# A change to a kernel

A Trainium2 kernel in raw Bass. Each change is traced through the code before it is run; then its result is given, and at the end why.

## The inputs

From the reference program:

~~~python
D_MODEL = 1024
BATCH = 1
SEQ = 256
DEPTH = 1
SSM_EXPAND = 2
D_INNER = SSM_EXPAND * D_MODEL
SSM_HEAD_DIM = 64
SSM_HEADS = D_INNER // SSM_HEAD_DIM
SSM_GROUPS = 4
SSM_STATE = 128
SSM_CONV = 4
SSM_CHUNK = 128
D_CONV = D_INNER + 2 * SSM_GROUPS * SSM_STATE
ATT_HEADS = 16
ATT_HEAD_DIM = 64
ATT_KV_GROUPS = 4
ATT_HPG = ATT_HEADS // ATT_KV_GROUPS
ATT_WIDTH = ATT_HEADS * ATT_HEAD_DIM
KV_WIDTH = ATT_KV_GROUPS * ATT_HEAD_DIM
CMP_BLOCK = 32
CMP_STRIDE = 16
CMP_HIDDEN = 256
SLC_BLOCK = 64
SLC_TOPK = 16
WINDOW = 512
ATT_Q_BLOCK = 64
FORCE_BONUS = 1000.0
N_BRANCH = 2
EPS = 1e-6
NEG_INF = -1e30
IN_SIZES = (D_INNER, D_CONV, SSM_HEADS, ATT_WIDTH, 6 * KV_WIDTH, 3 * ATT_HEADS, ATT_WIDTH, N_BRANCH * D_MODEL)
IN_SPLITS = tuple(int(v) for v in np.cumsum(IN_SIZES)[:-1])
IN_TOTAL = int(sum(IN_SIZES))
kernel_name = 'hybrid_ssd_nsa_griffin_block'
_drawn_inputs = setup_inputs
def setup_inputs(seed: int = 0) -> dict:
    key = jax.random.key(seed)
    ks = jax.random.split(key, 24)
    nl = DEPTH
    def nrm(k, shape, sd):
        return jax.random.normal(k, shape, jnp.float32) * sd
    dt0 = jnp.exp(jax.random.uniform(ks[9], (nl, SSM_HEADS), jnp.float32, math.log(1e-3), math.log(1e-1)))
    fan_cmp = CMP_BLOCK * ATT_HEAD_DIM
    return {
        'x': nrm(ks[0], (BATCH, SEQ, D_MODEL), 1.0),
        'c': nrm(ks[1], (BATCH, D_MODEL), 1.0),
        'w_ada': nrm(ks[2], (nl, D_MODEL, 3 * D_MODEL), 0.5 * D_MODEL ** -0.5),
        'b_ada': nrm(ks[3], (nl, 3 * D_MODEL), 0.01),
        'g_pre': 1.0 + nrm(ks[4], (nl, D_MODEL), 0.05),
        'g_post': 1.0 + nrm(ks[5], (nl, D_MODEL), 0.05),
        'w_in': nrm(ks[6], (nl, D_MODEL, IN_TOTAL), D_MODEL ** -0.5),
        'conv_w': nrm(ks[7], (nl, SSM_CONV, D_CONV), SSM_CONV ** -0.5),
        'conv_b': nrm(ks[8], (nl, D_CONV), 0.01),
        'dt_bias': dt0 + jnp.log(-jnp.expm1(-dt0)),
        'a_log': jnp.log(jax.random.uniform(ks[10], (nl, SSM_HEADS), jnp.float32, 1.0, 16.0)),
        'd_skip': 1.0 + nrm(ks[11], (nl, SSM_HEADS), 0.1),
        'g_ssm_norm': 1.0 + nrm(ks[12], (nl, D_INNER), 0.05),
        'w_ssm_out': nrm(ks[13], (nl, D_INNER, D_MODEL), D_INNER ** -0.5),
        'cmp_pos_k': nrm(ks[14], (nl, CMP_BLOCK, ATT_HEAD_DIM), 0.1),
        'cmp_w1_k': nrm(ks[15], (nl, fan_cmp, CMP_HIDDEN), fan_cmp ** -0.5),
        'cmp_w2_k': nrm(ks[16], (nl, CMP_HIDDEN, ATT_HEAD_DIM), CMP_HIDDEN ** -0.5),
        'cmp_pos_v': nrm(ks[17], (nl, CMP_BLOCK, ATT_HEAD_DIM), 0.1),
        'cmp_w1_v': nrm(ks[18], (nl, fan_cmp, CMP_HIDDEN), fan_cmp ** -0.5),
        'cmp_w2_v': nrm(ks[19], (nl, CMP_HIDDEN, ATT_HEAD_DIM), CMP_HIDDEN ** -0.5),
        'w_nsa_out': nrm(ks[20], (nl, ATT_WIDTH, D_MODEL), ATT_WIDTH ** -0.5),
        'w_out': nrm(ks[21], (nl, D_MODEL, D_MODEL), D_MODEL ** -0.5),
    }
def setup_inputs(seed=0):
    import zlib
    import numpy as np
    out = dict(_drawn_inputs(seed))
    spreads = {}
    factors = {'b_ada': 4.38,
     'conv_b': 8.0,
     'd_skip': 2.923,
     'g_ssm_norm': 2.891,
     'cmp_pos_k': 64.0,
     'cmp_pos_v': 6.157,
     'cmp_w1_k': 5.192,
     'cmp_w2_k': 5.071}
    for name, (base, spread) in spreads.items():
        noise = np.random.default_rng([zlib.crc32(name.encode()), seed]).standard_normal(out[name].shape)
        drawn = base * np.exp(spread * noise) if base else spread * noise
        out[name] = jnp.asarray(drawn.astype(out[name].dtype))
    for name, factor in factors.items():
        out[name] = (out[name] * factor).astype(out[name].dtype)
    return out
~~~

## The kernel

This version passes the check below. Parts that the changes do not touch are left out, as marked.

~~~python
import math
import numpy as np
import concourse.bass as bass
from concourse import mybir
P = 128
SEQ, D_MODEL = 256, 1024
D_INNER, SSM_HEADS, HEAD_DIM, SSM_GROUPS, STATE, CHUNK = 2048, 32, 64, 4, 128, 128
ATT_HEADS, KV_GROUPS, HPG = 16, 4, 4
CMP_BLOCK, CMP_STRIDE, CMP_HIDDEN = 32, 16, 256
N_CMP = (SEQ - CMP_BLOCK) // CMP_STRIDE + 1
EPS = 1e-6
NEG = -1e30
KT = D_MODEL // P
# ... lines 14 to 29 left out
def weight_units():
    units = [("dtg", 0, 0)]
    units += [("b", j, 0) for j in range(4)] + [("c", j, 0) for j in range(4)]
# ... lines 33 to 44 stand in the diff
    return units
UNITS = weight_units()
# ... lines 47 to 49 left out
def schedule():
    after = {}
# ... lines 52 to 59 stand in the diff
        b = 17 + 8 * g
        put(b, ("xt", (g, 0)))
# ... lines 62 to 68 left out
        put(b + 9, ("ssq", g))
        for j in range(TPG + 2):
# ... lines 71 to 99 stand in the diff
    steps = []
    for u in range(len(UNITS)):
# ... lines 102 to 110 left out
SPLIT_IDX, NATIVE_IDX, TILE_IDX = {}, {}, {}
for _u, (_kind, _j, _part) in enumerate(UNITS):
    if _kind in NATIVE:
        NATIVE_IDX[_u] = len(NATIVE_IDX)
    else:
        SPLIT_IDX[_u] = len(SPLIT_IDX)
# ... lines 117 to 123 stand in the diff
    HAPPENS[_s] = _seen.get(_s[0], 0)
# ... lines 125 to 142 left out
    elif _kind in ("z", "za", "w1k", "w1v"):
# ... lines 144 to 156 left out
for _name, _n in (("ident", P), ("ones", P), ("tri", P), ("tri_strict", P), ("mask_sl", P), ("mask_qk", P),
# ... lines 158 to 163 stand in the diff
    ALU, ACT, AX = mybir.AluOpType, mybir.ActivationFunctionType, mybir.AxisListType
    cursor = [(nc.sbuf_base + 63) // 64 * 64]
    def place(name, shape, dt, at=None):
        size = (int(np.prod(shape[1:])) * (2 if dt == bf16 else 4) + 63) // 64 * 64
        off = cursor[0] if at is None else at
        if at is None:
            cursor[0] += size
        return nc.alloc_sbuf_tensor_at(name, shape, dt, offset=off)
# ... lines 172 to 174 left out
    RAW = place("w_raw", [P, RAW_SLOTS, 1024], f32)
# ... lines 176 to 182 left out
    CW = place("conv_half", [P, 120], f32)
    MOD = place("mod", [P, 16], f32)
    AB = place("ada_scale", [P, 16], f32)
    GG = place("gate_times_g", [P, 2, 8], f32)
    GATE = place("att_gate", [P, 2, ATT_HEADS, 3], f32)
    SM = place("softmax_small", [P, 2, 4, 4], f32)
    ys_at = cursor[0]
    F0 = place("dt_gate_T", [P, SEQ], f32)
    DTT = place("dt_gate_tok", [P, 2, P], f32)
    DT = place("dt", [P, 2, SSM_HEADS], f32)
    DTW = place("dt_work", [P, 6, 2, SSM_HEADS], f32)
    ADT4 = place("adt4", [P, 2, 4, SSM_HEADS], f32)
# ... lines 195 to 199 left out
    AEX = place("exp_a_log", [P, SSM_HEADS], f32)
# ... lines 201 to 213 left out
    over_at = cursor[0]
    kb = 1024
    assert over_at + 48 * kb <= 229344, over_at
    ADA = place("w_ada_shift_scale", [P, KT, 2048], f32, at=z_at)
# ... lines 218 to 224 stand in the diff
    BTOK = place("b_tok", [P, 4, STATE], f32, at=q_at + 16 * kb)
# ... lines 226 to 242 left out
    TH = place("tanh_tmp", [P, 2, SEQ], f32, at=over_at + 44 * kb)
    HIDK = place("hid_k_T", [P, 2, 60], f32, at=over_at + 46 * kb)
# ... lines 245 to 267 stand in the diff
    def par(name, lo=0, hi=None):
        a, b = PAR[name]
        return PR[:, a + lo:(b if hi is None else a + hi)]
# ... lines 271 to 274 left out
    SB = [nc.alloc_psum_tensor(f"score{i}", [P, 512], f32) for i in range(2)]
    TB = [nc.alloc_psum_tensor(f"small{i}", [P, 512], f32) for i in range(2)]
    YB = [nc.alloc_psum_tensor(f"y{i}", [P, 512], f32) for i in range(2)]
    sems = {}
    def sem(name):
        if name not in sems:
            sems[name] = nc.alloc_semaphore(name)
        return sems[name]
    ada_in = [sem(f"ada_in{k}") for k in range(KT)]
    w_in = [sem(f"w_in{r}") for r in range(RAW_SLOTS)]
    par_in_s, cst_in_s, cst2_in_s, x_in, al_in, al2_in, xr_in, out_done = map(
        sem, ("params_in", "consts_in", "consts2_in", "x_in", "alibi_in", "alibi2_in", "xr_in", "out_done"))
    hi_ready, lo_ready, unit_mm, native_mm = map(sem, ("hi_ready", "lo_ready", "unit_mm", "native_mm"))
    g_free, t_full, t_free, s_full, s_free, y_full, y_free = (
# ... lines 289 to 298 stand in the diff
    mm_done = [sem("mm0"), sem("mm1")]
# ... lines 300 to 307 stand in the diff
    def conv_src(kind, j):
# ... lines 309 to 311 left out
    def wait_small_full(eng, key):
        eng.wait_ge(t_full[T_IDX[key] % 2], T_IDX[key] // 2 + 1)
    def wait_small_out(eng, key):
        eng.wait_ge(t_free[T_IDX[key] % 2], T_IDX[key] // 2 + 1)
    def wait_tile_full(eng, tile):
        u = UNITS.index(tile + (LAST_PART.get(tile[0], 0),))
        if u in SPLIT_IDX:
            eng.wait_ge(unit_mm, SPLIT_IDX[u] + 1)
        else:
            eng.wait_ge(native_mm, NATIVE_IDX[u] + 1)
# ... lines 322 to 326 left out
    def wait_tile_out(eng, tile):
        if tile in out_count:
            eng.wait_ge(g_free[TILE_IDX[tile] % 2], out_count[tile])
        else:
            eng.wait_ge(gated, TH_IDX[tile] + 1)
# ... lines 332 to 336 left out
        kind, j, part = UNITS[u]
# ... lines 338 to 352 left out
    with nc.Block() as block:
        @block.sync
        def _(sp):
# ... lines 356 to 366 left out
            for u in range(2, len(UNITS)):
                if u >= RAW_SLOTS:
                    v = u - RAW_SLOTS
                    if v in SPLIT_IDX:
                        sp.wait_ge(lo_ready, SPLIT_IDX[v] + 1)
# ... lines 372 to 389 stand in the diff
            pe.wait_ge(cst_in_s, 16)
            pe.wait_ge(sqx_done, 1)
            for k in range(KT):
                last = nc.tensor.matmul(YB[0][:, 0:SEQ], cst("ones"), SQX[:, k, :], start=(k == 0), stop=(k == KT - 1))
            last.then_inc(ssx_full, 1)
# ... lines 395 to 409 stand in the diff
                    pe.wait_ge(t_free[n % 2], n // 2)
                return TB[n % 2]
            def end_small(ins, key):
                ins.then_inc(t_full[T_IDX[key] % 2], 1)
            tiles = list(TILE_IDX)
            def weight_unit(u):
                kind, j, part = UNITS[u]
                if kind == "ag":
# ... lines 418 to 426 stand in the diff
                bank = GB[tile % 2]
                if part == 0 and tile >= 2:
# ... lines 429 to 468 left out
            for step in STEPS:
# ... lines 470 to 472 left out
                elif what == "dtT":
# ... lines 474 to 476 left out
                    for c in range(2):
                        last = nc.tensor.transpose(bank[:, P * c:P * c + P], F0[:, P * c:P * c + P], ident)
                    end_small(last, key)
# ... lines 480 to 486 stand in the diff
                                         cst("tri"), start=True, stop=True)
                    last = nc.tensor.matmul(bank[:, 256:256 + SSM_HEADS], cst("tri_strict"), ADT4[:, 0, 0, :],
# ... lines 489 to 600 left out
                    wait_tile_out(pe, ("vw" if i else "vs", 0))
                    wait_tile_out(pe, ("vw" if i else "vs", 1))
# ... lines 603 to 607 left out
                elif what == "cs":
                    key = step + (0,)
# ... lines 610 to 615 stand in the diff
                            o = 256 * qt + 16 * h
# ... lines 617 to 660 left out
                elif what == "pv":
                    n = Y_IDX[step]
                    bank = YB[n % 2]
                    if n >= 2:
# ... lines 665 to 671 stand in the diff
                        wait_small_out(pe, ("pt", h, 0))
                        wait_small_out(pe, ("pt", h, 1))
                    nc.tensor.matmul(bank[:, 0:SEQ], VC[:, g, i % 2, :], PCT[:, g, :], start=True, stop=False,
                                     skip_group_check=True)
                    for b in range(2):
                        for kt in range(2):
                            for k in range(2):
                                src = PT[:, k, b, 0:SEQ] if kt == 0 else PT[:, k, b, SEQ:SEQ + P]
# ... lines 680 to 692 stand in the diff
                        wait_y_out(pe, ("pv", 7))
# ... lines 694 to 697 left out
        def _(act):
# ... lines 699 to 710 left out
            def read_out(tile):
                if tile is None:
                    return
# ... lines 714 to 721 stand in the diff
                        act.wait_ge(gated, max(v for k, v in TH_IDX.items() if k[0] in CONV and conv_index(*k) == ci - 2) + 1)
                    nc.scalar.activation(ACC[:, ci % 2, :], bank, ACT.Identity, bias=CW[:, 96 + col:97 + col],
                                         scale=CW[:, 4 * col + 3:4 * col + 4]).then_inc(conv_acc, 1)
# ... lines 725 to 740 left out
                elif kind in ("kc", "vc"):
                    nc.scalar.copy(KVC[:, j + 2 * (kind == "vc"), :], bank).then_inc(g_free[t % 2], 1)
# ... lines 743 to 748 stand in the diff
                        for dup in range(2):
# ... lines 750 to 755 left out
                elif kind == "mg":
                    nc.scalar.activation(MT[:, j, :], bank, ACT.Tanh, scale=0.5).then_inc(g_free[t % 2], 1)
                elif kind == "nsa":
# ... lines 759 to 765 stand in the diff
            act.wait_ge(x_in, 16)
            nc.scalar.activation(SQX[:], XT[:], ACT.Square).then_inc(sqx_done, 1)
            act.wait_ge(par_in_s, 16)
            nc.scalar.activation(AEX[:], par("a_log"), ACT.Exp).then_inc(a_exp, 1)
# ... lines 770 to 779 stand in the diff
            for n in range(1, AHEAD):
                split_hi(n)
            act.wait_ge(cw_ready, 1)
            done = None
            for step in LATE_STEPS:
# ... lines 785 to 787 left out
                release = t_free[T_IDX[key] % 2] if key in T_IDX else None
# ... lines 789 to 795 left out
                elif what == "dtT":
                    wait_small_full(act, key)
                    nc.scalar.copy(DTT[:], bank[:, 0:2 * P].rearrange("p (c f) -> p c f", c=2)).then_inc(release, 1)
# ... lines 799 to 808 stand in the diff
                    nc.scalar.copy(HI4[:], bank[:, 0:2 * P].rearrange("p (c l) -> p c l", c=2)).then_inc(hi4_done, 1)
# ... lines 810 to 841 left out
                elif what == "ynhi":
                    act.wait_ge(ynf_done, i + 1)
                    nc.scalar.copy(YNH[:, i, :], YT[:, i % 2, :]).then_inc(ynh_done, 1)
                elif what == "hidT":
                    wait_small_full(act, key)
# ... lines 847 to 864 stand in the diff
                                              bank[rows, 0:256].rearrange("p (g d) -> p g d", g=KV_GROUPS))
                    last.then_inc(release, 1)
# ... lines 867 to 887 left out
                elif what == "pt":
                    wait_small_full(act, key)
                    if i >= 2:
                        wait_y_full(act, ("pv", i // 2 - 1))
                    nc.scalar.copy(PT[:, i % 2, :, 0:SEQ], bank[:, :].rearrange("p (b q) -> p b q", b=2)).then_inc(release, 1)
# ... lines 893 to 903 stand in the diff
        def _(dve):
            count = [0]
            def link(ins):
                count[0] += 1
                ins.then_inc(dve_seq, 1)
                dve.wait_ge(dve_seq, count[0])
# ... lines 910 to 923 left out
            def read_out(tile):
# ... lines 925 to 929 left out
                if kind in CONV:
                    ci, col = conv_index(kind, j), conv_src(kind, j)
                    dve.wait_ge(conv_acc, ci + 1)
                    for tap in (2, 1, 0):
                        s = 3 - tap
                        ins = nc.vector.scalar_tensor_tensor(ACC[:, ci % 2, s:SEQ], GB[t % 2][:, 0:SEQ - s],
# ... lines 936 to 953 left out
                    gate(tile, HID[0:60, int(kind == "w1v"), :], GB[t % 2][0:60, 0:CMP_HIDDEN], 60)
                elif kind in ("ks", "kw"):
                    br = int(kind == "kw")
                    for half in range(2):
                        for dup in range(2):
                            dve.wait_ge(kh_done, 8 * br + 4 * j + 4)
                            rows = slice(64 * dup, 64 * dup + 64)
# ... lines 961 to 963 left out
                elif kind == "q":
                    for half in range(2):
                        dve.wait_ge(qh_done, 2 * j + 2)
                        last = nc.vector.scalar_tensor_tensor(QS[64:128, 2 * j + half, :], GB[t % 2][64 * half:64 * half + 64, 0:SEQ],
                                                              HEAD_DIM ** -0.5, QS[0:64, 2 * j + half, :], ALU.mult, ALU.subtract)
# ... lines 969 to 974 stand in the diff
                    if j >= 2:
                        dve.wait_ge(ml_done, j - 1)
# ... lines 977 to 986 left out
            nc.vector.tensor_scalar(RX[:, 0, :], YB[0][:, 0:SEQ], 1.0 / D_MODEL, EPS, ALU.mult, ALU.add).then_inc(varx_done, 1)
            dve.wait_ge(rx_done, 1)
# ... lines 989 to 998 stand in the diff
                                        ALU.add).then_inc(h_f32, 1)
# ... lines 1000 to 1007 left out
            for step in LATE_STEPS:
# ... lines 1009 to 1011 left out
                release = t_free[T_IDX[key] % 2] if key in T_IDX else None
                if what == "gemm":
# ... lines 1014 to 1016 left out
# ... lines 1017 to 1045 stand in the diff
                    nc.vector.tensor_tensor(TP[32:64], acs[32:64], HI4[32:64], ALU.subtract).then_inc(cols_ready, 1)
                    nc.vector.tensor_copy(ST[64:96], HI4[64:96]).then_inc(cols_ready, 1)
# ... lines 1048 to 1097 left out
                elif what == "cs":
                    wait_small_full(dve, key)
                    dve.wait_ge(cst2_in_s, 16)
                    sc = bank[:, :].rearrange("p (t h j) -> p t h j", t=2, h=ATT_HEADS)
# ... lines 1102 to 1105 left out
                    nc.vector.tensor_tensor(CSW[:], CSW[:], CSM[:, 0].unsqueeze(3).to_broadcast([P, 2, ATT_HEADS, 16]),
# ... lines 1107 to 1113 stand in the diff
                    valid = cst("valid_c").rearrange("p (t j) -> p t j", t=2).unsqueeze(2).to_broadcast([P, 2, ATT_HEADS, 16])
# ... lines 1115 to 1135 left out
                elif what == "pt":
                    key1 = step + (1,)
# ... lines 1138 to 1145 stand in the diff
                elif what == "pv":
                    n = Y_IDX[step]
                    wait_y_full(dve, step)
                    dve.wait_ge(gated, TH_IDX[("za", i)] + 1)
                    nc.vector.tensor_tensor(ZA[:, i, :], ZA[:, i, :], YB[n % 2][:, 0:SEQ], ALU.mult).then_inc(y_free[n % 2], 1)
# ... lines 1151 to 1178 stand in the diff
            def link(ins):
# ... lines 1180 to 1187 stand in the diff
                pool.wait_ge(consts_made, n + 1)
            pool.wait_ge(cst_in_s, 16)
            pool.wait_ge(cst2_in_s, 16)
            nc.gpsimd.tensor_copy(IDB[:], cst("ident")).then_inc(consts_made, 1)
            nc.gpsimd.tensor_copy(MSL[:], cst("mask_sl")).then_inc(consts_made, 1)
            nc.gpsimd.tensor_copy(MQK[:], cst("mask_qk")).then_inc(consts_made, 1)
            def moving_rows(quad):
                for c in range(2):
                    oh = cst("onehot", 4 * quad, 4 * quad + 4).unsqueeze(2).to_broadcast([P, 4, P])
                    nc.gpsimd.tensor_tensor(MV[:, c, :, :], TP[:, c, :].unsqueeze(1).to_broadcast([P, 4, P]), oh,
                                            ALU.mult).then_inc(mv_done, 1)
# ... lines 1199 to 1205 stand in the diff
                    g = i[0]
# ... lines 1207 to 1221 left out
                elif what == "ea":
                    wait_small_out(pool, key)
                    g = i // 2
                    nc.gpsimd.tensor_tensor(CE[:], EA[:], CTT[:, g, CHUNK:SEQ].unsqueeze(1).to_broadcast([P, 4, P]),
# ... lines 1226 to 1248 stand in the diff
    onehot = (i[:, None] % SSM_HEADS == np.arange(SSM_HEADS)[None, :]).astype(f)
# ... lines 1250 to 1300 left out
    for u, (kind, j, part) in enumerate(UNITS):
        if kind in w1:
# ... lines 1303 to 1338 left out
~~~

## The check

Each version is built for the chip and then run in the instruction-level simulator with its race detector on. The run must end, and the outputs must be finite and agree with the reference within bounds. A version can fail by a data race, a semaphore race, a deadlock, NaN or inf, wrong values, a read of memory that it has not written, or a refusal by the build. The simulator fills memory that was never written with NaN and refuses most reads of bytes that still belong to an earlier tile. The race detector takes semaphore waits and drains, with what follows from them, as order. Queue order serves between TensorE's matmuls and transposes, except in the row-tile case below; on another engine it does not order a compute instruction's write after an earlier compute instruction's read, whatever the distance. It also counts as data races, when nothing orders them, two engines on one PSUM bank and 32-partition quadrant, reads included; two matmuls from different row tiles of one tiling mode into one bank and quadrant; and two Pool instructions in which different Q7 cores both read or both write the same 16 partitions, the cores being counted from each operand's start partition. A wait on an engine's compute instruction covers its earlier compute instructions. Most reads of SBUF or PSUM bytes last written under another tensor's name are refused, padding included.

## Change 1, to the kernel above

~~~diff
--- before.py
+++ after.py
@@ -33,12 +33,13 @@
     for g in range(SSM_GROUPS):
         units += [("x", TPG * g + j, 0) for j in range(TPG)] + [("z", TPG * g + j, 0) for j in range(TPG)]
     units += [("kc", j, 0) for j in range(2)] + [("vc", j, 0) for j in range(2)]
+    units += [("za", j, 0) for j in range(6)]
+    units += [("za", 6, 0), ("ag", 0, 0), ("za", 7, 0), ("ag", 0, 1)]
     units += [("w1k", 0, part) for part in range(4)] + [("w1v", 0, part) for part in range(4)]
-    for kind in ("ks", "vs", "kw", "vw"):
-        units += [(kind, j, 0) for j in range(2)]
-    for j in range(8):
-        units += [("q", j, 0), ("ag", 0, j)]
-    units += [("za", j, 0) for j in range(8)]
+    units += [("q", j, 0) for j in range(8)]
+    for n, kind in enumerate(("ks", "kw", "vs", "vw")):
+        for j in range(2):
+            units += [(kind, j, 0)] + ([("ag", 0, 2 + 2 * n + j)] if n < 3 else [])
     units += [("mg", j, 0) for j in range(16)]
     units += [("ssm", j, part) for j in range(8) for part in range(2)]
     units += [("nsa", j, 0) for j in range(8)] + [("out", j, 0) for j in range(8)]
@@ -52,8 +53,9 @@
     def put(u, *steps):
         after.setdefault(u, []).extend(steps)
     put(2, ("dtT", 0))
-    put(6, ("acs", 0))
-    put(8, ("bt", 0))
+    put(3, ("dtE", 0))
+    put(4, ("dtL", 0))
+    put(8, ("bt", 0), ("acs", 0))
     put(11, ("cb", 0))
     put(12, ("cb", 1))
     for g in range(SSM_GROUPS):
@@ -71,29 +73,31 @@
             for ahead, name in ((2, "ynlo"), (1, "ynhi"), (0, "yn")):
                 if 0 <= j - ahead < TPG:
                     put(b + 11 + j, (name, TPG * g + j - ahead))
-    put(43, ("blk", 0))
-    put(45, ("blk", 1))
-    put(51, ("hidT", 0))
-    put(54, ("hidT", 1))
-    put(55, ("kcp", 0))
-    put(56, ("vcp", 0))
-    put(58, ("vt", 0))
-    put(62, ("vt", 1))
-    za = UNITS.index(("za", 0, 0))
-    put(za, ("agR", 0))
-    put(za + 1, ("agT", 0))
-    put(za + 1, ("cs", 0))
-    put(za + 3, ("cs2", 0))
-    put(za + 5, ("ct", 0))
-    put(za + 6, ("ct", 1))
+    put(47, ("blk", 1))
+    put(48, ("blk", 0))
+    at = UNITS.index
+    put(at(("w1k", 0, 3)) + 2, ("hidT", 0))
+    put(at(("w1v", 0, 3)) + 2, ("hidT", 1))
+    put(at(("w1v", 0, 3)) + 1, ("kcp", 0))
+    put(at(("w1v", 0, 3)) + 4, ("vcp", 0))
+    put(at(("vs", 1, 0)) + 2, ("vt", 0))
+    put(at(("vw", 1, 0)) + 2, ("vt", 1))
+    put(at(("q", 0, 0)) + 1, ("zero", 0))
+    put(at(("ag", 0, 7)), ("agG", 0))
+    put(at(("q", 7, 0)) + 2, ("cs", 0))
+    put(at(("q", 7, 0)) + 4, ("cs2", 0))
+    put(at(("q", 7, 0)) + 6, ("ct", 0))
+    put(at(("q", 7, 0)) + 7, ("ct", 1))
+    t0 = at(("kw", 1, 0)) + 2
     for h in range(ATT_HEADS):
-        put(za + 2 + 2 * h, ("sc", h))
-        put(za + 3 + 2 * h, ("ex", h))
-        put(za + 4 + 2 * h, ("ps", h))
-        put(za + 6 + 2 * h, ("pt", h))
+        put(t0 + 2 * h, ("sc", h))
+        put(t0 + 1 + 2 * h, ("ex", h))
+        put(t0 + 2 + 2 * h, ("ps", h))
+        put(t0 + 4 + 2 * h, ("pt", h))
+    last_h = at(("mg", 15, 0))
     for p in range(ATT_HEADS // 2):
-        put(za + 10 + 4 * p, ("pv", p))
-        put(max(za + 26, za + 11 + 4 * p), ("osp", p))
+        put(t0 + 8 + 4 * p, ("pv", p))
+        put(max(last_h + 3, t0 + 9 + 4 * p), ("osp", p))
     out0 = UNITS.index(("out", 0, 0))
     for m in range(7):
         put(out0 + 1 + m, ("osq", m))
@@ -117,7 +121,7 @@
     if _part == 0 and _kind != "ag":
         TILE_IDX[(_kind, _j)] = len(TILE_IDX)
 SPLIT_UNITS = sorted(SPLIT_IDX)
-T_STEPS = ("dtT", "acs", "bt", "cb", "xt", "ea", "st", "ssq", "hidT", "kcp", "vcp", "vt", "cs", "ct", "pt", "agT")
+T_STEPS = ("dtT", "acs", "bt", "cb", "xt", "ea", "st", "ssq", "hidT", "kcp", "vcp", "vt", "cs", "ct", "pt")
 T_IDX, S_IDX, Y_IDX, HAPPENS = {}, {}, {}, {}
 _seen = {}
 for _s in STEPS:
@@ -158,6 +162,7 @@
                   ("onehot", SSM_HEADS), ("bias_c", 2 * 16 * 16), ("valid_c", 2 * 16)):
     _cst(_name, _n)
 RAW_SLOTS, HI_SLOTS, LO_SLOTS = 4, 4, 4
+FINAL_DVE = 6
 AHEAD = LO_SLOTS - 1
 def build(nc, xT, par_in, cst_in, alibi_q, alibi_k, w_ada1, wpack, out):
     f32, f32r, bf16 = mybir.dt.float32, mybir.dt.float32r, mybir.dt.bfloat16
@@ -218,7 +223,6 @@
     XT = place("x_T", [P, KT, SEQ], f32, at=over_at)
     SQX = place("x_sq", [P, KT, SEQ], f32, at=over_at + 8 * kb)
     RX = place("rstd_x", [P, 2, SEQ], f32, at=over_at + 16 * kb)
-    ROWS = place("ada_rows", [P, 512], f32, at=over_at + 18 * kb)
     XG = place("x_conv_T", [P, 2, TPG, SEQ], f32, at=q_at)
     BTT = place("b_T", [P, 4, SEQ], f32, at=q_at + 8 * kb)
     CTT = place("c_T", [P, 4, SEQ], f32, at=q_at + 12 * kb)
@@ -245,23 +249,22 @@
     KCH = place("k_cmp_hi", [P, KV_GROUPS, 16], f32r, at=over_at + 46 * kb + 512)
     KCL = place("k_cmp_lo", [P, KV_GROUPS, 16], f32r, at=over_at + 46 * kb + 768)
     MT = place("merge_tanh", [P, 16, SEQ], f32, at=over_at)
-    CSW = place("cmp_scores", [P, 2, ATT_HEADS, 16], f32, at=over_at)
-    CSM = place("cmp_small", [P, 3, 2, ATT_HEADS], f32, at=over_at + 2 * kb)
+    CSW = place("cmp_scores", [P, 2, ATT_HEADS, 16], f32, at=ys_at + 4 * kb)
+    CSM = place("cmp_small", [P, 3, 2, ATT_HEADS], f32, at=ys_at + 6 * kb)
     E = place("probs", [P, 2, 2, 384], f32, at=over_at + 16 * kb)
     PT = place("probs_T", [P, 2, 2, 384], f32, at=over_at + 22 * kb)
-    PC = place("cmp_probs", [P, 2, ATT_HEADS, 32], f32, at=over_at + 22 * kb)
+    PC = place("cmp_probs", [P, 2, ATT_HEADS, 32], f32, at=ys_at)
     PCT = place("cmp_probs_T", [P, KV_GROUPS, SEQ], f32, at=over_at + 28 * kb)
     VC = place("v_cmp", [P, KV_GROUPS, 2, P], f32, at=over_at + 32 * kb)
     ALQ = place("alibi_q", [P, ATT_HEADS * SEQ], bf16, at=over_at + 36 * kb)
     ALK = place("alibi_k", [P, 2, SEQ], bf16, at=over_at + 47 * kb)
-    VT = place("v_T", [P, 2, SEQ], f32, at=over_at + 26 * kb)
+    VT = place("v_T", [P, 2, SEQ], f32, at=over_at + 44 * kb)
     OH = place("o_hi", [P, 8, SEQ], f32r, at=h_at)
     OL = place("o_lo", [P, 8, SEQ], f32r, at=h_at + 8 * kb)
     MH = place("merged_hi", [P, 8, SEQ], f32r, at=z_at)
     ML = place("merged_lo", [P, 8, SEQ], f32r, at=z_at + 8 * kb)
     MTMP = place("merge_tmp", [P, 2, 2, SEQ], f32, at=over_at + 16 * kb)
     SQO = place("out_sq", [P, 2, SEQ], f32, at=over_at + 20 * kb)
-    ROWS2 = place("ada_gate_rows", [P, 256], f32, at=over_at + 4 * kb)
     RF = place("rstd_out", [P, 2, SEQ], f32, at=over_at + 24 * kb)
     XR = place("x_residual", [P, 8, SEQ], f32, at=over_at + 28 * kb)
     OUT = place("out_T", [P, 8, SEQ], f32, at=q_at - 8 * kb)
@@ -289,10 +292,10 @@
         [sem(f"{n}{b}") for b in range(2)]
         for n in ("g_free", "t_full", "t_free", "s_full", "s_free", "y_full", "y_free"))
     consts_made, zeros = sem("consts_made"), sem("zeros")
-    cw_ready, sqx_done, ssx_full, varx_done, rx_done, ada_full, rows_done, modT_full, h_f32, h_hi, h_ready = map(
-        sem, ("cw_ready", "sqx", "ssx_full", "varx", "rx", "ada_full", "rows", "modT_full", "h_f32", "h_hi_done", "h_ready"))
-    abs_done, dt_exp, dt_u, dt_ln, a_exp, gate_tanh, adt_done, hi4_done, cols_ready = map(
-        sem, ("abs", "dt_exp", "dt_u", "dt_ln", "a_exp", "gate_tanh", "adt", "hi4", "cols_ready"))
+    cw_ready, sqx_done, ssx_full, varx_done, rx_done, ada_full, h_f32, h_hi, h_ready = map(
+        sem, ("cw_ready", "sqx", "ssx_full", "varx", "rx", "ada_full", "h_f32", "h_hi_done", "h_ready"))
+    abs_done, dt_exp, dt_u, dt_ln, dt_inv, a_exp, gate_tanh, adt_done, hi4_done, cols_ready = map(
+        sem, ("abs", "dt_exp", "dt_u", "dt_ln", "dt_inv", "a_exp", "gate_tanh", "adt", "hi4", "cols_ready"))
     conv_acc, th_full, gated = map(sem, ("conv_acc_s", "th_full", "gated"))
     xds_done, mv_done, ce_done, ypre_done, ysq_done, rn_done, ynf_done, ynh_done, yn_done = map(
         sem, ("xds", "mv", "ce", "ypre", "ysq", "rn", "ynf", "ynh", "yn"))
@@ -300,8 +303,9 @@
     blk_done = [sem("blk0"), sem("blk1")]
     kch_done, kh_done, qh_done, cs_sub, cs_exp, pc_done, max_done, p_done, oh_done, o_split = map(
         sem, ("kch", "kh", "qh", "cs_sub", "cs_exp", "pc", "max", "p", "oh", "o_split"))
-    rows2_done, mf_done, mh_done, ml_done, osq_full, varf_done, rf_done, fin_done = map(
-        sem, ("rows2", "mf", "mh", "ml", "osq_full", "varf", "rf", "fin"))
+    gg_done, mf_done, mh_done, ml_done, osq_full, varf_done, rf_done = map(
+        sem, ("gg", "mf", "mh", "ml", "osq_full", "varf", "rf"))
+    fin_done = [sem("fin_vector"), sem("fin_gpsimd")]
     dve_seq, act_seq, pool_seq = sem("dve_seq"), sem("act_seq"), sem("pool_seq")
     def conv_index(kind, j):
         return {"b": j, "c": 4 + j, "x": 8 + j}[kind]
@@ -372,18 +376,18 @@
                     else:
                         sp.wait_ge(native_mm, NATIVE_IDX[v] + 1)
                 sp.dma_start(RAW[:, u % RAW_SLOTS, :], wpack[u]).then_inc(w_in[u % RAW_SLOTS], 16)
-                if u == UNITS.index(("q", 0, 0)):
+                if u == UNITS.index(("ks", 0, 0)):
                     wait_small_full(sp, ("vcp", 0, 0))
-                    sp.wait_ge(zeros, 8)
+                    sp.wait_ge(zeros, 6)
                     sp.dma_start(ALQ[0:6].bitcast(mybir.dt.uint16), alibi_q).then_inc(al_in, 16)
                     sp.dma_start(ALK[0:6].bitcast(mybir.dt.uint16), alibi_k).then_inc(al2_in, 16)
                 if u == UNITS.index(("out", 0, 0)):
                     wait_y_out(sp, ("pv", 7))
                     sp.dma_start(XR[:], xT).then_inc(xr_in, 16)
-            for m in range(8):
-                sp.wait_ge(fin_done, m + 1)
-                sp.dma_start(out[:, m, :], OUT[:, m, :]).then_inc(out_done, 16)
-            sp.wait_ge(out_done, 8 * 16)
+            for m, (who, value) in ((6, (1, 1)), (0, (0, 1)), (2, (0, 2)), (4, (0, 3))):
+                sp.wait_ge(fin_done[who], value)
+                sp.dma_start(out[:, m:m + 2, :], OUT[:, m:m + 2, :]).then_inc(out_done, 16)
+            sp.wait_ge(out_done, 4 * 16)
         @block.tensor
         def _(pe):
             ident = cst("ident")
@@ -395,15 +399,10 @@
             pe.wait_ge(par_in_s, 16)
             for k in range(KT):
                 pe.wait_ge(ada_in[k], 16)
-                for j in range(4):
-                    last = nc.tensor.matmul(SB[0][32 * j:32 * j + 1, :], par("c", k, k + 1), ADA[:, k, 512 * j:512 * j + 512],
-                                            start=(k == 0), stop=(k == KT - 1))
+                for t in range(16):
+                    last = nc.tensor.matmul(SB[0][:, t:t + 1], ADA[:, k, P * t:P * t + P], par("c", k, k + 1),
+                                            start=(k == 0 and t == 0), stop=(k == KT - 1), skip_group_check=True)
             last.then_inc(ada_full, 1)
-            pe.wait_ge(rows_done, 4)
-            pe.wait_ge(zeros, 1)
-            for m in range(4):
-                last = nc.tensor.transpose(SB[1][:, P * m:P * m + P], ROWS[:, P * m:P * m + P], ident)
-            last.then_inc(modT_full, 1)
             def begin_small(key):
                 n = T_IDX[key]
                 if n >= 2:
@@ -418,9 +417,9 @@
                     if part == 0:
                         wait_y_out(pe, ("y", 15))
                     pe.wait_ge(w_in[u % RAW_SLOTS], 16 * (u // RAW_SLOTS + 1))
-                    for q in range(4):
-                        last = nc.tensor.matmul(YB[1][32 * q:32 * q + 1, 0:256], par("c", part, part + 1),
-                                                RAW[:, u % RAW_SLOTS, 256 * q:256 * q + 256], start=(part == 0), stop=(part == KT - 1))
+                    for t in range(KT):
+                        last = nc.tensor.matmul(YB[1][:, t:t + 1], RAW[:, u % RAW_SLOTS, P * t:P * t + P], par("c", part, part + 1),
+                                                start=(part == 0 and t == 0), stop=(part == KT - 1), skip_group_check=True)
                     last.then_inc(native_mm, 1)
                     return
                 tile = TILE_IDX[(kind, j)]
@@ -480,7 +479,7 @@
                 elif what == "acs":
                     key = step + (0,)
                     bank = begin_small(key)
-                    pe.wait_ge(adt_done, 1)
+                    pe.wait_ge(adt_done, 2)
                     pe.wait_ge(cst2_in_s, 16)
                     for c in range(2):
                         nc.tensor.matmul(bank[:, P * c:P * c + P], ADT4[:, c, :, :].rearrange("p r h -> p (r h)"),
@@ -610,6 +609,7 @@
                     bank = begin_small(key)
                     for j in (6, 7):
                         wait_tile_out(pe, ("q", j))
+                    pe.wait_ge(zeros, 4)
                     wait_small_out(pe, ("kcp", 0, 0))
                     for qt in range(2):
                         for h in range(ATT_HEADS):
@@ -665,7 +665,7 @@
                         pe.wait_ge(y_free[n % 2], n // 2)
                     g = (2 * i) // HPG
                     if i == 0:
-                        pe.wait_ge(rows2_done, 4)
+                        pe.wait_ge(gg_done, 1)
                         wait_small_out(pe, ("ct", 0, 0))
                         wait_small_out(pe, ("ct", 1, 0))
                     for h in (2 * i, 2 * i + 1):
@@ -680,13 +680,6 @@
                                 last = nc.tensor.matmul(bank[64 * k:64 * k + 64, P * kt:SEQ], V[:, b, kt, g, :], src,
                                                         start=False, stop=(b == 1 and kt == 1), skip_group_check=True)
                     last.then_inc(y_full[n % 2], 1)
-                elif what == "agT":
-                    key = step + (0,)
-                    bank = begin_small(key)
-                    pe.wait_ge(rows2_done, 4)
-                    for m in range(2):
-                        last = nc.tensor.transpose(bank[:, P * m:P * m + P], ROWS2[:, P * m:P * m + P], ident)
-                    end_small(last, key)
                 elif what == "osq":
                     if i == 0:
                         wait_y_out(pe, ("pv", 6))
@@ -714,8 +707,7 @@
                 kind, j = tile
                 t = TILE_IDX[tile]
                 bank = GB[t % 2][:, 0:SEQ]
-                if kind != "out" or True:
-                    wait_tile_full(act, tile)
+                wait_tile_full(act, tile)
                 if kind in CONV:
                     ci, col = conv_index(kind, j), conv_src(kind, j)
                     if ci >= 2:
@@ -743,6 +735,8 @@
                 elif kind in ("vs", "vw"):
                     if kind == "vw":
                         wait_small_full(act, ("vt", 0, 0))
+                    else:
+                        wait_tile_out(act, ("w1v", 0))
                     nc.scalar.copy(VT[:, j, :], bank).then_inc(g_free[t % 2], 1)
                 elif kind in ("ks", "kw"):
                     for half in range(2):
@@ -759,7 +753,8 @@
                     act.wait_ge(mf_done, j + 1)
                     nc.scalar.copy(MH[:, j, :], MTMP[:, j % 2, 1, :]).then_inc(mh_done, 1)
                 elif kind == "out":
-                    nc.scalar.copy(OUT[:, j, :], bank)
+                    act.wait_ge(gg_done, 2)
+                    nc.scalar.mul(OUT[:, j, :], bank, GG[:, 1, j:j + 1])
                     if j >= 2:
                         act.wait_ge(osq_full, j - 1)
                     nc.scalar.activation(SQO[:, j % 2, :], bank, ACT.Square).then_inc(g_free[t % 2], 1)
@@ -770,10 +765,6 @@
             act.wait_ge(varx_done, 1)
             nc.scalar.activation(RX[:, 0, :], RX[:, 0, :], ACT.Sqrt).then_inc(rx_done, 1)
             split_hi(0)
-            act.wait_ge(zeros, 1)
-            act.wait_ge(ada_full, 1)
-            for j in range(4):
-                nc.scalar.copy(ROWS[32 * j:32 * j + 1, :], SB[0][32 * j:32 * j + 1, :]).then_inc(rows_done, 1)
             for k in range(KT):
                 act.wait_ge(h_f32, k + 1)
                 nc.scalar.copy(HH[:, k, :], XT[:, k, :]).then_inc(h_hi, 1)
@@ -799,10 +790,14 @@
                     wait_small_out(act, key)
                     nc.scalar.activation(GATE[:], DTT[:, :, GATE_ROW:GATE_ROW + 48].rearrange("p c (h n) -> p c h n", n=3),
                                          ACT.Tanh, scale=0.5).then_inc(gate_tanh, 1)
+                elif what == "dtE":
                     act.wait_ge(abs_done, 1)
                     nc.scalar.activation(DTW[:, 2], DTW[:, 0], ACT.Exp, scale=-1.0).then_inc(dt_exp, 1)
+                elif what == "dtL":
                     act.wait_ge(dt_u, 1)
                     nc.scalar.activation(DTW[:, 4], DTW[:, 3], ACT.Ln).then_inc(dt_ln, 1)
+                    act.wait_ge(dt_ln, 1)
+                    nc.scalar.activation(DTW[:, 5], DTW[:, 4], ACT.Exp, scale=-1.0).then_inc(dt_inv, 1)
                 elif what == "acs":
                     wait_small_full(act, key)
                     nc.scalar.activation(DS[:], bank[:, 256:256 + SSM_HEADS], ACT.Exp)
@@ -847,18 +842,18 @@
                     if i == 0:
                         nc.scalar.mul(HIDK[:].rearrange("p k n -> p (k n)"), bank[:, 0:120], 0.5).then_inc(release, 1)
                     else:
-                        act.wait_ge(zeros, 2)
+                        act.wait_ge(zeros, 1)
                         for k in range(2):
                             src = bank[:, 60 * k:60 * k + 60].rearrange("p (g j) -> p g j", g=KV_GROUPS).unsqueeze(2)
                             last = nc.scalar.mul(HVR[:, k, :, :, 0:N_CMP], src.to_broadcast([P, KV_GROUPS, 4, N_CMP]), 0.5)
                         last.then_inc(release, 1)
                 elif what == "kcp":
                     wait_small_full(act, key)
-                    act.wait_ge(zeros, 5)
+                    act.wait_ge(zeros, 4)
                     nc.scalar.copy(KCH[:, :, 0:N_CMP], bank[:, 0:60].rearrange("p (g j) -> p g j", g=KV_GROUPS)).then_inc(kch_done, 1)
                 elif what == "vcp":
                     wait_small_full(act, key)
-                    act.wait_ge(zeros, 3)
+                    act.wait_ge(zeros, 2)
                     for hh in range(4):
                         rows = slice(32 * hh, 32 * hh + 32)
                         last = nc.scalar.copy(VC[rows, :, hh // 2, 64 * (hh % 2):64 * (hh % 2) + 64],
@@ -893,11 +888,6 @@
                 elif what == "osp":
                     wait_y_out(act, ("pv", i))
                     nc.scalar.copy(OH[:, i, :], ZA[:, i, :]).then_inc(oh_done, 1)
-                elif what == "agR":
-                    act.wait_ge(zeros, 7)
-                    act.wait_ge(native_mm, NATIVE_IDX[UNITS.index(("ag", 0, KT - 1))] + 1)
-                    for j in range(4):
-                        nc.scalar.copy(ROWS2[32 * j:32 * j + 1, :], YB[1][32 * j:32 * j + 1, 0:256]).then_inc(rows2_done, 1)
             act.wait_ge(varf_done, 1)
             nc.scalar.activation(RF[:, 0, :], RF[:, 0, :], ACT.Sqrt).then_inc(rf_done, 1)
         @block.vector
@@ -969,6 +959,8 @@
                     last.then_inc(g_free[t % 2], 1)
                 elif kind == "ssm":
                     wait_tile_full(dve, tile)
+                    if j == 0:
+                        wait_small_full(dve, ("ct", 1, 0))
                     nc.vector.scalar_tensor_tensor(YS[:, j, :], MT[:, j, :], 1.0, bank, ALU.add, ALU.mult).then_inc(g_free[t % 2], 1)
                 elif kind == "nsa":
                     wait_tile_full(dve, tile)
@@ -989,10 +981,8 @@
             link(nc.vector.reciprocal(RX[:, 1, :], RX[:, 0, :]))
             link(nc.vector.tensor_tensor(XT[:], XT[:], RX[:, 1, :].unsqueeze(1).to_broadcast([P, KT, SEQ]), ALU.mult))
             split_lo(0)
-            dve.wait_ge(modT_full, 1)
-            rows = SB[1][:, :].rearrange("p (m j r) -> p j m r", m=4, j=4)[:, :, :, 0]
-            link(nc.vector.tensor_tensor(MOD[:].rearrange("p (j m) -> p j m", j=4), rows,
-                                         par("b_ada", 0, 16).rearrange("p (j m) -> p j m", j=4), ALU.add))
+            dve.wait_ge(ada_full, 1)
+            link(nc.vector.tensor_tensor(MOD[:], SB[0][:, 0:16], par("b_ada", 0, 16), ALU.add))
             link(nc.vector.scalar_tensor_tensor(AB[:, 0:8], MOD[:, 8:16], 1.0, par("g_pre"), ALU.add, ALU.mult))
             for k in range(KT):
                 nc.vector.tensor_scalar(XT[:, k, :], XT[:, k, :], AB[:, k:k + 1], MOD[:, k:k + 1], ALU.mult,
@@ -1017,29 +1007,9 @@
                     done = finished_tile(i)
                 elif what == "flush":
                     read_out(done)
-                elif what == "dtT":
-                    wait_small_out(dve, key)
-                    x = DTT[:, :, 0:SSM_HEADS]
-                    nc.vector.scalar_tensor_tensor(DTW[:, 0], x, -1.0, x, ALU.mult, ALU.max).then_inc(abs_done, 1)
-                    nc.vector.tensor_scalar(DTW[:, 1], x, 0.0, None, ALU.max)
-                    dve.wait_ge(dt_exp, 1)
-                    nc.vector.tensor_scalar(DTW[:, 3], DTW[:, 2], 1.0, None, ALU.add).then_inc(dt_u, 1)
-                    dve.wait_ge(dt_u, 1)
-                    nc.vector.tensor_scalar(DT[:], DTW[:, 3], 1.0, None, ALU.subtract)
-                    link(nc.vector.reciprocal(DTW[:, 5], DTW[:, 3]))
-                    link(nc.vector.tensor_tensor(DT[:], DTW[:, 2], DT[:], ALU.subtract))
-                    link(nc.vector.tensor_tensor(DT[:], DT[:], DTW[:, 5], ALU.mult))
-                    link(nc.vector.tensor_tensor(DT[:], DT[:], DTW[:, 1], ALU.add))
-                    dve.wait_ge(dt_ln, 1)
-                    link(nc.vector.tensor_tensor(DT[:], DT[:], DTW[:, 4], ALU.add))
-                    dve.wait_ge(a_exp, 1)
-                    link(nc.vector.tensor_tensor(DTW[:, 0], DT[:], AEX[:].unsqueeze(1).to_broadcast([P, 2, SSM_HEADS]), ALU.mult))
-                    nc.vector.tensor_scalar(ADT4[:], DTW[:, 0].unsqueeze(2).to_broadcast([P, 2, 4, SSM_HEADS]), -1.0, None,
-                                            ALU.mult).then_inc(adt_done, 1)
-                    dve.wait_ge(gate_tanh, 1)
-                    nc.vector.tensor_scalar(GATE[:], GATE[:], 0.25, 0.25, ALU.mult, ALU.add)
                 elif what == "acs":
                     dve.wait_ge(hi4_done, 1)
+                    dve.wait_ge(adt_done, 2)
                     dve.wait_ge(consts_made, 7)
                     acs = bank[:, 0:2 * P].rearrange("p (c l) -> p c l", c=2)
                     nc.vector.tensor_copy(TP[0:32], HI4[0:32]).then_inc(cols_ready, 1)
@@ -1107,7 +1077,7 @@
                                             ALU.subtract).then_inc(cs_sub, 1)
                 elif what == "cs2":
                     dve.wait_ge(cs_exp, 1)
-                    dve.wait_ge(zeros, 6)
+                    dve.wait_ge(zeros, 5)
                     link(nc.vector.tensor_reduce(CSM[:, 1], CSW[:], AX.X, ALU.add))
                     link(nc.vector.reciprocal(CSM[:, 2], CSM[:, 1]))
                     nc.vector.tensor_tensor(CSM[:, 0], CSM[:, 2], GATE[:, :, :, 0], ALU.mult)
@@ -1138,8 +1108,6 @@
                     wait_small_full(dve, key1)
                     if i >= 2:
                         wait_y_full(dve, ("pv", i // 2 - 1))
-                    if i < 2:
-                        wait_small_full(dve, ("ct", 1, 0))
                     nc.vector.tensor_copy(PT[:, i % 2, :, SEQ:SEQ + P],
                                           TB[T_IDX[key1] % 2][:, 0:SEQ].rearrange("p (b q) -> p b q", b=2)
                                           ).then_inc(t_free[T_IDX[key1] % 2], 1)
@@ -1151,28 +1119,23 @@
                 elif what == "osp":
                     dve.wait_ge(oh_done, i + 1)
                     nc.vector.tensor_tensor(OL[:, i, :], ZA[:, i, :], OH[:, i, :], ALU.subtract).then_inc(o_split, 1)
-                elif what == "agT":
-                    wait_small_full(dve, key)
-                    rows = bank[:, 0:2 * P].rearrange("p (m j r) -> p j m r", m=2, j=4)[:, :, :, 0]
-                    nc.vector.tensor_tensor(GG[:, 0, :].rearrange("p (j m) -> p j m", j=4), rows,
-                                            par("b_ada", 16, 24).rearrange("p (j m) -> p j m", j=4), ALU.add).then_inc(release, 1)
-                    wait_small_out(dve, key)
-                    link(nc.vector.tensor_tensor(GG[:, 1, :], GG[:, 0, :], par("g_post"), ALU.mult))
+                elif what == "agG":
+                    dve.wait_ge(native_mm, NATIVE_IDX[UNITS.index(("ag", 0, KT - 1))] + 1)
+                    nc.vector.tensor_tensor(GG[:, 0, :], YB[1][:, 0:KT], par("b_ada", 16, 24), ALU.add).then_inc(gg_done, 1)
+                    dve.wait_ge(gg_done, 1)
+                    nc.vector.tensor_tensor(GG[:, 1, :], GG[:, 0, :], par("g_post"), ALU.mult).then_inc(gg_done, 1)
             dve.wait_ge(osq_full, 8)
             nc.vector.tensor_scalar(RF[:, 0, :], YB[0][:, 0:SEQ], 1.0 / D_MODEL, 4.0 * EPS, ALU.mult, ALU.add).then_inc(varf_done, 1)
             dve.wait_ge(rf_done, 1)
-            link(nc.vector.reciprocal(RF[:, 1, :], RF[:, 0, :]))
+            nc.vector.reciprocal(RF[:, 1, :], RF[:, 0, :]).then_inc(rf_done, 1)
+            dve.wait_ge(rf_done, 2)
             dve.wait_ge(xr_in, 16)
             wait_tile_out(dve, ("out", 6))
             wait_tile_out(dve, ("out", 7))
-            for m in range(9):
-                if m < 8:
-                    nc.vector.scalar_tensor_tensor(OUT[:, m, :], OUT[:, m, :], GG[:, 1, m:m + 1], RF[:, 1, :], ALU.mult,
-                                                   ALU.mult).then_inc(dve_seq, 1)
-                    count[0] += 1
-                if m >= 1:
-                    dve.wait_ge(dve_seq, count[0] - (1 if m < 8 else 0))
-                    nc.vector.tensor_tensor(OUT[:, m - 1, :], OUT[:, m - 1, :], XR[:, m - 1, :], ALU.add).then_inc(fin_done, 1)
+            for m in range(0, FINAL_DVE, 2):
+                r = RF[:, 1, :].unsqueeze(1).to_broadcast([P, 2, SEQ])
+                link(nc.vector.tensor_tensor(OUT[:, m:m + 2, :], OUT[:, m:m + 2, :], r, ALU.mult))
+                nc.vector.tensor_tensor(OUT[:, m:m + 2, :], OUT[:, m:m + 2, :], XR[:, m:m + 2, :], ALU.add).then_inc(fin_done[0], 1)
         @block.gpsimd
         def _(pool):
             made = [0]
@@ -1180,8 +1143,6 @@
                 made[0] += 1
                 ins.then_inc(pool_seq, 1)
                 pool.wait_ge(pool_seq, made[0])
-            nc.gpsimd.memset(ROWS[:], 0.0).then_inc(zeros, 1)
-            pool.wait_ge(zeros, 1)
             for n, (ap, value) in enumerate(((ST[0:64].bitcast(f32), 1.0), (TP[64:128], -1.0), (ONZ[0:64].bitcast(f32), 1.0),
                                              (ONZ[64:128].bitcast(f32), 0.0))):
                 nc.gpsimd.memset(ap, value).then_inc(consts_made, 1)
@@ -1199,7 +1160,28 @@
             for step in STEPS:
                 what, i = step
                 key = step + (0,)
-                if what == "acs":
+                if what == "dtT":
+                    wait_small_out(pool, key)
+                    x = DTT[:, :, 0:SSM_HEADS]
+                    link(nc.gpsimd.tensor_scalar(DTW[:, 1], x, 0.0, None, ALU.max))
+                    link(nc.gpsimd.tensor_scalar(DTW[:, 0], DTW[:, 1], 2.0, None, ALU.mult))
+                    nc.gpsimd.tensor_tensor(DTW[:, 0], DTW[:, 0], x, ALU.subtract).then_inc(abs_done, 1)
+                    pool.wait_ge(gate_tanh, 1)
+                    nc.gpsimd.tensor_scalar(GATE[:], GATE[:], 0.25, 0.25, ALU.mult, ALU.add).then_inc(adt_done, 1)
+                    pool.wait_ge(dt_exp, 1)
+                    nc.gpsimd.tensor_scalar(DTW[:, 3], DTW[:, 2], 1.0, None, ALU.add).then_inc(dt_u, 1)
+                    pool.wait_ge(dt_u, 1)
+                    link(nc.gpsimd.tensor_scalar(DT[:], DTW[:, 3], 1.0, None, ALU.subtract))
+                    link(nc.gpsimd.tensor_tensor(DT[:], DTW[:, 2], DT[:], ALU.subtract))
+                    pool.wait_ge(dt_inv, 1)
+                    link(nc.gpsimd.tensor_tensor(DT[:], DT[:], DTW[:, 5], ALU.mult))
+                    link(nc.gpsimd.tensor_tensor(DT[:], DT[:], DTW[:, 1], ALU.add))
+                    link(nc.gpsimd.tensor_tensor(DT[:], DT[:], DTW[:, 4], ALU.add))
+                    pool.wait_ge(a_exp, 1)
+                    link(nc.gpsimd.tensor_tensor(DTW[:, 0], DT[:], AEX[:].unsqueeze(1).to_broadcast([P, 2, SSM_HEADS]), ALU.mult))
+                    nc.gpsimd.tensor_scalar(ADT4[:], DTW[:, 0].unsqueeze(2).to_broadcast([P, 2, 4, SSM_HEADS]), -1.0, None,
+                                            ALU.mult).then_inc(adt_done, 1)
+                elif what == "acs":
                     pool.wait_ge(cols_ready, 4)
                     moving_rows(0)
                 elif what == "xt" and i[1] == 0:
@@ -1226,23 +1208,29 @@
                                             ALU.mult).then_inc(ce_done, 1)
                     if i + 1 < QUADS:
                         moving_rows(i + 1)
-                elif what == "blk" and i == 0:
+                elif what == "blk" and i == 1:
                     nc.gpsimd.memset(HVR[:], 0.0).then_inc(zeros, 1)
-                elif what == "blk":
                     compress_blocks(pool, nc.gpsimd, 1)
+                    pool.wait_ge(blk_done[0], 16)
                     nc.gpsimd.memset(VC[:], 0.0).then_inc(zeros, 1)
                     nc.gpsimd.memset(KCH[:].bitcast(f32), 0.0).then_inc(zeros, 1)
                     nc.gpsimd.memset(KCL[:].bitcast(f32), 0.0).then_inc(zeros, 1)
-                elif what == "vt" and i == 0:
-                    wait_small_full(pool, ("vcp", 0, 0))
+                elif what == "zero":
                     wait_y_full(pool, ("y", 15))
                     wait_y_full(pool, ("y", 14))
-                    pool.wait_ge(yn_done, 16)
                     nc.gpsimd.memset(PC[:], 0.0).then_inc(zeros, 1)
-                    nc.gpsimd.memset(ROWS2[:], 0.0).then_inc(zeros, 1)
+                    wait_small_full(pool, ("vcp", 0, 0))
                     pool.wait_ge(gated, TH_IDX[("w1v", 0)] + 1)
                     nc.gpsimd.memset(ALK[:], 0.0)
                     nc.gpsimd.memset(ALQ[:], 0.0).then_inc(zeros, 1)
+            pool.wait_ge(rf_done, 2)
+            pool.wait_ge(xr_in, 16)
+            wait_tile_out(pool, ("out", 6))
+            wait_tile_out(pool, ("out", 7))
+            r = RF[:, 1, :].unsqueeze(1).to_broadcast([P, KT - FINAL_DVE, SEQ])
+            link(nc.gpsimd.tensor_tensor(OUT[:, FINAL_DVE:KT, :], OUT[:, FINAL_DVE:KT, :], r, ALU.mult))
+            nc.gpsimd.tensor_tensor(OUT[:, FINAL_DVE:KT, :], OUT[:, FINAL_DVE:KT, :], XR[:, FINAL_DVE:KT, :],
+                                    ALU.add).then_inc(fin_done[1], 1)
 def host_constants():
     f = np.float32
     i = np.arange(P)
~~~

### Trace

1. The diff, in order.
- `weight_units`: `za` and `ag` move ahead, then `w1k`/`w1v`, `q`, and `ks`/`kw`/`vs`/`vw` mixed with `ag` 2 to 7.
- `schedule`: new `dtE`, `dtL`, `zero`, `agG`; `agR` and `agT` go; `acs`, `blk`, `hidT`, `kcp`, `vcp`, `vt`, `cs` and attention steps shift.
- Placement: `ROWS`, `ROWS2` go; `CSW`, `CSM`, `PC` go to `ys_at`; `VT` goes to `over_at + 44 kb`.
- Semaphores: `dt_inv`, `gg_done`, two `fin_done`; `zeros` is renumbered.
- SP: new wait values; the output leaves in four DMAs.
- PE: both ada products become column matmuls in `SB[0]` and `YB[1]`.
- ACT: `vs` wait, `out` scaled by `GG`, the dt chain split.
- DVE: dt work removed, `agG` added, final loop halved to pairs.
- Pool: dt chain, renumbered memsets, final pair 6 to 7.

2. Unit numbers: `dtg` 0, `b` 1-4, `c` 5-8, `x`/`z` 9-40, `kc` 41-42, `vc` 43-44, `za0-6` 45-51, `ag0` 52, `za7` 53, `ag1` 54, `w1k` 55-58, `w1v` 59-62, `q` 63-70, `ks0` 71, `ag2` 72, `ks1` 73, `ag3` 74, `kw0` 75, `ag4` 76, `kw1` 77, `ag5` 78, `vs0` 79, `ag6` 80, `vs1` 81, `ag7` 82, `vw0` 83, `vw1` 84, `mg` 85-100, `ssm` 101-116, `nsa` from 117. So `t0` = 79, `agG` sits at 82, `pv` 0 at 87, `pv` 7 and `osp` 7 at 115 and 116. Every `ag` part occurs once, 0 to 7 in order.

3. Column matmuls. For `k=0, t=0` `start` clears the bits of the bank on all four quadrants; for `t=1..15` at `k=0` the bit is clear, so the write overwrites, and `k=1..7` add. The Trainium skill's PSUM page allows exactly this: `first_mm` only on the first matmul of the bank, with disjoint columns. Column `t` holds rows `128t+p`, the order of the old `(j m)` split, so `MOD` and `b_ada` agree. `RAW[:, slot, P*t:P*t+P]` is the same packed row, now stationary.

4. `YB[1]` from unit 52 to 82. Does anything else write the bank? `wait_y_out(pe, ("y", 15))` precedes part 0, and the next Y user is `pv` with `n=16`, bank 0, behind `pe.wait_ge(gg_done, 1)`. The DVE read of `YB[1][:, 0:KT]` carries that first increment, so `pv` 1 cannot meet it. `ssq` for group 3 stands at unit 50, so the y work it sums lies before 52; the exact `y` lines are left out.

5. dt chain. Pool: `DTW1 = max(x,0)`, `DTW0 = 2*DTW1 - x` = |x|, `abs_done` 1. ACT at `dtE` makes `DTW2`, `dt_exp` 1; Pool makes `DTW3`, `dt_u` 1; ACT at `dtL` makes `DTW4`, waits on its own `dt_ln`, then `DTW5 = exp(-ln u) = 1/u`, `dt_inv` 1. Pool waits `dt_inv` before reading `DTW5`, and this covers `DTW4`. The overwrite of `DTW0` follows `dt_exp`, which covers the ACT read of it. Every Pool dependence has `link` or a wait; all operands are SBUF and start at partition 0.
`adt_done` gets one from `GATE` and one from `ADT4`; PE and DVE wait for 2, the total, so neither increment can stand in for the other. No cycle: Pool waits for `gate_tanh`, which ACT issues in `dtT`, before `dtE`.

6. `zeros`: `HVR` 1, `VC` 2, `KCH` 3, `KCL` 4, `PC` 5, `ALQ` 6 (`ALK` is earlier on Pool). Waits: `hidT` 1, `vcp` 2, `kcp` and PE `cs` 4, `cs2` 5, SP 6. All match.
Can SP stall? It waits at `ks0` (71) for zeros 6, which needs `vcp` (66) and `gated` for `w1v`. Weights through 71 are already issued, so PE reaches 66.
Can Pool stall in `zero` (64)? It waits for `vcp`, whose producers need only zeros 1 and 2, given at 47. `PC` is incremented before that wait.

7. `pool.wait_ge(blk_done[0], 16)` sits at 47 while `blk` 0 is at 48 on another engine. Does that engine need a Pool step after 47 first? Remaining candidates include the `ea` steps of group 3; their units lie in left-out lines between `b`=41 and `ssq` at 50. The printed lines show no cycle. The body of `compress_blocks` is left out.

8. `ys_at`: `PC` takes 0-4096 bytes, `CSW` 4096-6144, `CSM` 6144-6528. The start holds `F0`, `DTT`, `DT`, `DTW` and part of `ADT4`. The `PC` memset waits for `y` 14 and 15, after all the dt uses. `CSW` is written on DVE after `cs` is full; PE at `cs` waited for `q` 6 and 7 out, incremented by DVE, so earlier DVE reads are covered as well as PE ones. `YS` later overwrites all three: `wait_small_full(dve, ("ct", 1, 0))` follows PE's reads of `PC`, and through `pc_done` the `cs2` reads. Closed.

9. `VT` at 44-46 kb is `TH`'s range; `HIDK` starts at 46. The last `TH` user is now `w1v`, and `vs` waits for `wait_tile_out(act, ("w1v", 0))`, that is `gated` past it. `vw` waits for `vt` 0 full. `vt` 0 comes at 83, and `vw0` is read out later; no cycle. The dropped DVE wait on `ct` in `pt` guarded `PC` at 22 kb, which has left.

10. Does `pv` 0 (87) see `V` from `vt` 1 (86)? Its printed waits are `y_free`, `gg_done`, `ct`, and `pt` 0 and 1, which come at 83 and 85, before `vt` 1. Suspicion: an unordered read of `V`. But `pt` 2 is also at 87, and its puts come before `pv`'s. It claims two small tiles, keys 0 and 1, hence both `TB` banks; `begin_small` waits on `t_free` for each bank's previous user, and `vt` 1 is among these. So PE has waited for the ACT copy before `pv` 0. Closed, provided the left-out step builder keeps the list order.

11. `kw` now follows `q`. Does `sc` 0 at 79 need an explicit wait? Its lines are left out. The `vs0` gemm at 79 reuses the bank of `kw0`, two tiles back, and waits for `g_free`; `vs1` at 81 does so for `kw1`, needed only from head 8. `ks` precede both. Ordered even without another wait.

12. `kcp` (63) precedes `hidT` 1 (64); it needs `HIDK` from `hidT` 0 (60), and `T_IDX` follows the new list. `osp` starts at 103, after ACT has met `mg15` full, so the `H` bytes are free. `osp` 7 at 116 stays before `nsa`.

13. Ending. ACT writes `bank * GG[:, 1, j]` after `gg_done` 2, squares the unscaled bank, and `g_free` on the square covers the earlier multiply. `rf_done` 1 is ACT's, 2 is DVE's, issued after DVE waited for 1, so no mix. DVE does 0-5 in three pairs (`fin_done[0]` 1, 2, 3), Pool 6-7 (`fin_done[1]` 1); both wait for `xr_in` and the out tiles. Four DMAs give 64, the final wait. Values equal the old product.

14. Weighing: no printed line shows a fault. The riskiest new access is `pv` 0 reading `V`, closed by `pt` 2's two bank claims; next is Pool's wait on `blk_done[0]`, and `ZA` written earlier at an address left out. The forecast is a pass.

Verdict before the run: it passes the check (chance of passing: 77 in 100).

### Result

The version passed the check.

## Why change 1 passed

A near version deadlocked:

~~~text
DeadlockException: Deadlock detected!
simulate(): machine quiescent with 14 timeline(s) still parked — deadlock:
  Core 0: DVE waits for PE, PE waits for DVE.
  Core 0: DVE is stuck at I-6773 (TensorCopy, kernel.py:1108): t_full1 (Sem127) is 18 and must be >= 23. PE I-3055 (Matmult, kernel.py:653) would add 1, but comes 4 instructions after I-3051, where PE is stuck; 16 more instructions would add to it.
  Core 0: PE is stuck at I-3051 (EventSemaphore, just before kernel.py:652): p (Sem182) is 4 and must be >= 8. DVE I-6780 (TensorScalarPtr, kernel.py:1100) would add 1, but comes 4 instructions after I-6773, where DVE is stuck; 59 more instructions would add to it.
[cut]
~~~

From that version to this one (the hunks that bear on the fault; 5 others are left out):

~~~diff
--- before.py
+++ after.py
@@ -37,8 +37,8 @@
     units += [("za", 6, 0), ("ag", 0, 0), ("za", 7, 0), ("ag", 0, 1)]
     units += [("w1k", 0, part) for part in range(4)] + [("w1v", 0, part) for part in range(4)]
-    for n, kind in enumerate(("ks", "vs", "kw", "vw")):
+    units += [("q", j, 0) for j in range(8)]
+    for n, kind in enumerate(("ks", "kw", "vs", "vw")):
         for j in range(2):
             units += [(kind, j, 0)] + ([("ag", 0, 2 + 2 * n + j)] if n < 3 else [])
-    units += [("q", j, 0) for j in range(8)]
     units += [("mg", j, 0) for j in range(16)]
     units += [("ssm", j, part) for j in range(8) for part in range(2)]
@@ -83,11 +83,11 @@
     put(at(("vs", 1, 0)) + 2, ("vt", 0))
     put(at(("vw", 1, 0)) + 2, ("vt", 1))
-    put(at(("vs", 0, 0)), ("zero", 0))
+    put(at(("q", 0, 0)) + 1, ("zero", 0))
     put(at(("ag", 0, 7)), ("agG", 0))
-    t0 = at(("q", 0, 0)) + 2
-    put(t0 + 7, ("cs", 0))
-    put(t0 + 9, ("cs2", 0))
-    put(t0 + 11, ("ct", 0))
-    put(t0 + 12, ("ct", 1))
+    put(at(("q", 7, 0)) + 2, ("cs", 0))
+    put(at(("q", 7, 0)) + 4, ("cs2", 0))
+    put(at(("q", 7, 0)) + 6, ("ct", 0))
+    put(at(("q", 7, 0)) + 7, ("ct", 1))
+    t0 = at(("kw", 1, 0)) + 2
     for h in range(ATT_HEADS):
         put(t0 + 2 * h, ("sc", h))
@@ -957,4 +960,6 @@
                 elif kind == "ssm":
                     wait_tile_full(dve, tile)
+                    if j == 0:
+                        wait_small_full(dve, ("ct", 1, 0))
                     nc.vector.scalar_tensor_tensor(YS[:, j, :], MT[:, j, :], 1.0, bank, ALU.add, ALU.mult).then_inc(g_free[t % 2], 1)
                 elif kind == "nsa":
@@ -1104,6 +1109,4 @@
                     if i >= 2:
                         wait_y_full(dve, ("pv", i // 2 - 1))
-                    if i < 2:
-                        wait_small_full(dve, ("ct", 1, 0))
                     nc.vector.tensor_copy(PT[:, i % 2, :, SEQ:SEQ + P],
                                           TB[T_IDX[key1] % 2][:, 0:SEQ].rearrange("p (b q) -> p b q", b=2)
~~~

The order of `ct` against `pt` is where this could most easily break. Here `put(at(("q", 7, 0)) + 7, ("ct", 1))` places `ct` 1 at unit 77, and `pt` 0 stands at 79 + 4 = 83. `PC` lies at `ys_at`, so its later overwrite by `YS` is held by `wait_small_full(dve, ("ct", 1, 0))` in `ssm`, where `j == 0`, long after `ct`.

The near version kept that wait inside `pt` for `i < 2`, with `ct` 1 at `t0 + 12`, `pt` 0 at `t0 + 4` and `pt` 1 at `t0 + 6`. DVE, parked at the `pt` 0 TensorCopy, needed `t_full1` 23 and had 18. With one tile per `cs` and `ct` step, the count closes: `pt` 1 gives 19, `cs` 20, `pt` 2 21, `pt` 3 22, `ct` 1 23. PE stood at `pt` 1 needing `p` 8, and that increment comes from DVE after the parked copy: `ps` 1 shares unit `t0 + 4` with `pt` 0 but is put later. So each engine waited for the other. The rule is from the code and the message: an in-order queue cannot pass a wait whose increment depends on a later instruction of that same queue.

The kernel before the change held the same wait safely, because `ct` 1 and `pt` 0 shared unit `za + 6` with `ct` put first.

The trace in hindsight. The forecast was right. Steps 8 and 9 came closest: step 8 names the `ssm` wait, and step 9 sees that the dropped `pt` wait guarded `PC` at 22 kb. Neither asks whether `ct` 1 (77) precedes `pt` 0 (83), the order that matters in the near run, and step 14 ranks `pv` 0 reading `V` as the riskiest instead. One clause of step 6 is false: the producers of `vcp` need more than `zeros` 1 and 2, since `kcp` (63) stands ahead of `hidT` 1 (64) on ACT and waits for `zeros` 4; Pool gives that at 47 too, so the step's conclusion holds. Step 7 rested on left-out `compress_blocks` and `ea` lines, step 10 on the left-out step builder, step 11 on the left-out `sc` lines. For this checker, the pass settles step 7's stall doubt and the ordering doubts of steps 10 and 11; it settles nothing about the chip.

To carry over. When steps are reordered around a wait on another engine's later product, list both queues' step units, ties in put order included, and check that the awaited step does not need an instruction behind the wait. When a buffer moves, move its guarding wait to the new overwriter.
